# A change to a kernel

A Trainium2 kernel in Tile. Each change is traced through the code before it is run; then its result is given, and at the end why.

## The inputs

From the reference program:

~~~python
D_MODEL = 1024
BATCH = 1
SEQ = 256
DEPTH = 1
DEC_BATCH = 1
DEC_SEQ = 2048
PAST_LEN = 128
D_MIX = D_MODEL
HEAD_DIM = 64
N_Q_HEADS = (D_MIX // 2) // HEAD_DIM
N_KV_HEADS = 2
Q_PER_KV = N_Q_HEADS // N_KV_HEADS
D_ATTN = N_Q_HEADS * HEAD_DIM
D_KV = N_KV_HEADS * HEAD_DIM
D_LRU = D_MIX - D_ATTN
N_LRU_BLOCKS = 8
LRU_BLOCK = D_LRU // N_LRU_BLOCKS
LRU_C = 8.0
CONV_W = 4
CONV_PAD = (2, 1)
D_IN = D_ATTN + 2 * D_KV + 2 * D_LRU
D_FF = 4 * D_MODEL
GRID_W = 64
ROPE_HALF = HEAD_DIM // 2
ROPE_THETA = 10000.0
Q_BLOCK = 128
EPS = 1e-6
kernel_name = "hymba_rglru_axial_gqa_encoder"
_drawn_inputs = setup_inputs
def setup_inputs(seed: int = 0) -> dict:
    key = jax.random.key(seed)
    ks = jax.random.split(key, 20)
    f32 = jnp.float32
    def nrm(k, shape, scale):
        return jax.random.normal(k, shape, f32) * scale
    a0 = jax.random.uniform(ks[12], (DEPTH, 2, D_LRU), f32, minval=0.9, maxval=0.999)
    return {
        "x_prompt": nrm(ks[0], (BATCH, SEQ, D_MODEL), 1.0),
        "x_sample": nrm(ks[1], (DEC_BATCH, DEC_SEQ, D_MODEL), 1.0),
        "norm_mix_g": 1.0 + nrm(ks[2], (DEPTH, D_MODEL), 0.02),
        "w_in": nrm(ks[3], (DEPTH, D_MODEL, D_IN), D_MODEL ** -0.5),
        "q_norm_g": 1.0 + nrm(ks[4], (DEPTH, HEAD_DIM), 0.02),
        "k_norm_g": 1.0 + nrm(ks[5], (DEPTH, HEAD_DIM), 0.02),
        "conv_w": nrm(ks[6], (DEPTH, CONV_W, D_LRU), CONV_W ** -0.5),
        "conv_b": nrm(ks[7], (DEPTH, D_LRU), 0.01),
        "lru_wa": nrm(ks[8], (DEPTH, 2, N_LRU_BLOCKS, LRU_BLOCK, LRU_BLOCK), LRU_BLOCK ** -0.5),
        "lru_ba": nrm(ks[9], (DEPTH, 2, D_LRU), 0.01),
        "lru_wx": nrm(ks[10], (DEPTH, 2, N_LRU_BLOCKS, LRU_BLOCK, LRU_BLOCK), LRU_BLOCK ** -0.5),
        "lru_bx": nrm(ks[11], (DEPTH, 2, D_LRU), 0.01),
        "lru_lambda": jnp.log(a0) - jnp.log1p(-a0),
        "w_out": nrm(ks[13], (DEPTH, D_MIX, D_MODEL), D_MIX ** -0.5),
        "norm_mlp_g": 1.0 + nrm(ks[14], (DEPTH, D_MODEL), 0.02),
        "w_up": nrm(ks[15], (DEPTH, D_MODEL, D_FF), D_MODEL ** -0.5),
        "w_down": nrm(ks[16], (DEPTH, D_FF, D_MODEL), D_FF ** -0.5),
        "norm_final_g": 1.0 + nrm(ks[17], (D_MODEL,), 0.02),
    }
def setup_inputs(seed=0):
    import zlib
    import numpy as np
    out = dict(_drawn_inputs(seed))
    spreads = {}
    factors = {'norm_mix_g': 4.647,
     'q_norm_g': 8.0,
     'k_norm_g': 8.0,
     'lru_ba': 36.691,
     'lru_bx': 33.948,
     'norm_mlp_g': 10.885,
     'norm_final_g': 8.213,
     'conv_b': 6.241}
    for name, (base, spread) in spreads.items():
        noise = np.random.default_rng([zlib.crc32(name.encode()), seed]).standard_normal(out[name].shape)
        drawn = base * np.exp(spread * noise) if base else spread * noise
        out[name] = __import__('jax').numpy.asarray(drawn.astype(out[name].dtype))
    for name, factor in factors.items():
        out[name] = (out[name] * factor).astype(out[name].dtype)
    return out
~~~

## The kernel

This version passes the check below. Parts that the changes do not touch are left out, as marked.

~~~python
import itertools
import math
from contextlib import ExitStack
import numpy as np
import concourse.bass as bass
import concourse.tile as tile
from concourse import mybir
from concourse._compat import with_exitstack
from concourse.masks import make_identity
F32 = mybir.dt.float32
FR = mybir.dt.float32r
AF = mybir.ActivationFunctionType
ALU = mybir.AluOpType
AX = mybir.AxisListType
PSUM = bass.MemoryType.PSUM
P = 128
D = 1024
KC = D // P
SEQ = 256
DEC = 2048
T = SEQ + DEC
NT = 512
EPS = 1e-6
NFF = 32
G = 4
NG = NFF // G
RAW_AT = 13
EVERY = 5
LRU_EVERY = 1
EVAC = 300
REST_PACE = 8
ORDER_S = [0, 6, 1, 10, 7, 2, 11, 8, 3, 12, 9, 13, 4, 5]
ORDER_T = [6, 4, 5, 7, 0, 1, 8, 2, 3, 9, 10, 11, 12, 13]
AHEAD = [4, 3, 3]
WBUFS = [3, 3, 3]
POOL_SUB = 3
PA_AT = 2
PA_END = 12
SWAP16 = [(i + 16) % 32 for i in range(32)]
V_GMIX, V_GMLP, V_GFIN = 0, 8, 16
V_QG, V_QGS, V_KG, V_KGS = 24, 25, 26, 27
V_CW, V_CB = 28, 44
V_BA, V_BX, V_LAM = 48, 56, 64
NV = 72
def f32(ap):
    return ap.bitcast(F32)
class Ticks:
    def __init__(self):
        self.active = []
    def spawn(self, g):
        self.active.append(g)
        return g
    def tick(self):
        for g in list(self.active):
            if next(g, self) is self:
                self.active.remove(g)
    def drain(self):
        while self.active:
            self.tick()
@with_exitstack
def trunk(ctx, tc, xT, w_in, w_out, w_up, w_down, vecs, wa, wx, cos, sin, outT):
# ... lines 62 to 67 left out
    gtt = nc.gpsimd.tensor_tensor
    scan = nc.vector.tensor_tensor_scan
    load = nc.sync.dma_start
    store = nc.sync.dma_start
    def loadr(out, src):
        load(f32(out), src)
    ticks = Ticks()
    tick, spawn = ticks.tick, ticks.spawn
    const = ctx.enter_context(tc.tile_pool(name="const", bufs=1))
    dram = ctx.enter_context(tc.tile_pool(name="dram", bufs=1, space=bass.MemoryType.DRAM))
    def dtile(shape, name):
        return dram.tile(shape, F32, name=name, tag=name)
    def ctile(shape, name, dt=F32):
        return const.tile(shape, dt, name=name, tag=name)
    vec = ctile([P, NV], "vec")
    load(vec, vecs)
    def vcol(i):
        return vec[:, i:i + 1]
# ... lines 86 to 91 left out
    segs = [("p", 0, SEQ)] + [(f"s{i}", SEQ + NT * i, NT) for i in range(4)]
# ... lines 93 to 96 left out
    r_d = {r: dtile([4, 2, P, n], f"r_d{r}") for r, n in (("p", SEQ), ("s", DEC))}
    gel_d = {r: dtile([4, P, n], f"gel_d{r}") for r, n in (("p", SEQ), ("s", DEC))}
    sp_d = [[dtile([P, DEC], f"sp{i}_d{c}") for i in range(3)] for c in range(4)]
    hb_d = [dtile([P, DEC], f"hb_d{c}") for c in range(4)]
    x2_d = {r: dtile([8, P, n], f"x2_d{r}") for r, _, n in segs}
    class WStream:
        def __init__(self, pool, srcs, saved, ahead, bufs, copy, sub):
            self.pool, self.srcs, self.ahead, self.copy, self.sub = pool, srcs, ahead, copy, sub
            self.saved = saved
            self.bufs = dict(zip(("wf", "wh", "wl"), bufs))
            self.at = [0, 0, 0]
            self.f, self.h, self.l = {}, {}, {}
            self.kept = {}
        def _tile(self, tag, dt, i):
            return self.pool.tile([P, 512], dt, tag=tag, name=f"{tag}_{i}", bufs=self.bufs[tag])
        def load(self, end):
            while self.at[0] < end:
                i = self.at[0]
                hi, _, first = self.saved[i]
                if first or hi is None:
                    self.f[i] = self._tile("wf", F32, i)
                    load(self.f[i], self.srcs[i])
                self.at[0] += 1
        def advance(self, now):
            self.load(min(now + self.ahead[0], len(self.srcs)))
            for st, a in list(enumerate(self.ahead))[1:]:
                while self.at[st] < min(now + a, len(self.srcs)):
                    i = self.at[st]
                    if i in self.kept:
                        tile_ = self.kept[i][st - 1]
                    else:
                        tile_ = self._tile(("wh", "wl")[st - 1], FR, i)
                    hi, lo, first = self.saved[i]
                    if st == 1:
                        self.h[i] = tile_
                        if i in self.f:
                            self.copy(i)(tile_, self.f[i])
                            if first and hi is not None:
                                store(hi, f32(tile_))
                        else:
                            loadr(tile_, hi)
                    else:
                        self.l[i] = tile_
                        f = self.f.pop(i, None)
                        if first:
                            self.sub(i)(tile_, f, f32(self.h[i]), op=ALU.subtract)
                            store(lo, f32(tile_))
                        else:
                            loadr(tile_, lo)
                    self.at[st] += 1
        def __getitem__(self, ik):
            i, k = ik
            s = slice(P * k, P * k + P)
            return self.h[i][:, s], self.l[i][:, s]
    def faster(g, every):
        for i, _ in enumerate(g):
            if i % (every + 1) != every:
                yield
    def evac(dst, src, r):
        with tc.high_priority(offset=EVAC):
            tt(dst, src, r, op=ALU.mult)
    def halves(src):
        return [src[:, 0:512], src[:, 512:1024]]
    def mm3(ps, wh, wl, xh, xl, first, last):
        mm(ps, wh, xh, start=first, stop=False)
        mm(ps, wh, xl, start=False, stop=False)
        mm(ps, wl, xh, start=False, stop=last)
    def rsqrt_newton(ps, r, w, mul):
        act(r, ps, AF.Abs_reciprocal_sqrt, bias=eps)
        mul(w, r, r, op=ALU.mult)
        stt(out=w, in0=ps, scalar=EPS, in1=w, op0=ALU.add, op1=ALU.mult)
        stt(out=r, in0=w, scalar=3.0, in1=r, op0=ALU.subtract, op1=ALU.mult)
    order_s, order_t = ORDER_S, ORDER_T
    keys = [("i", m, e) for m in order_s + order_t for e in range(2)]
    n1 = len(keys)
    for _ in segs:
        for m in range(0, KC, 2):
            keys += [("o", m + e, b) for b in range(2) for e in range(2)]
        keys += [(step, e) for step in up_down() for e in range(2)]
    srcs, saved, scratch = [], [], {}
    for key in keys:
# ... lines 178 to 184 left out
        srcs.append(halves(w)[e])
        first = key not in scratch
        if first:
            scratch[key] = [dtile([P, 512], f"w{t}_d{len(scratch)}") if t == "l" or key[0] == "i" else None
                            for t in ("h", "l")]
        saved.append((*scratch[key], first))
    nb = (len(srcs) - n1) // len(segs)
    wp = ctx.enter_context(tc.tile_pool(name="w", bufs=1))
    ws = WStream(wp, srcs, saved, AHEAD, WBUFS, lambda i: nc.vector.tensor_copy if i < 6 else nc.scalar.copy,
                 lambda i: gtt if n1 <= i < n1 + nb and i % POOL_SUB else tt)
    ps_m = ctx.enter_context(tc.tile_pool(name="psm", bufs=1, space=PSUM))
    banks = [itertools.cycle(("m0", "m1", "m2"))]
    def mm_tile(name):
        return ps_m.tile([P, NT], F32, tag=next(banks[0]), name=name)
# ... lines 199 to 207 left out
    def load_keys(r, k1, k2, o, n):
        for k, i in ((k1[0:64], 0), (k1[64:128], 1), (k2[0:64], 0)):
            loadr(k[:, :, o:o + n], k_d[r][i, :, o:o + n].rearrange("(a p) n -> p a n", a=2))
    def load_cat(r, t0, n, up):
        cat = []
        for i in range(4):
            c4 = up.tile([P, G, n], FR, tag=f"u{i % 2}", name=f"cat{i}")
            src = a_d[r][:, i] if i < 2 else r_d["p" if r == "p" else "s"][:, i - 2, :, t0:t0 + n]
            loadr(c4, src.rearrange("c p n -> p c n"))
            cat.append(c4)
        return cat
    with ExitStack() as c1:
        hp = c1.enter_context(tc.tile_pool(name="h1", bufs=2))
        cp = c1.enter_context(tc.tile_pool(name="c1", bufs=1))
        xs_ = right.enter_context(ExitStack())
        xp = xs_.enter_context(tc.tile_pool(name="x1", bufs=KC, side="right"))
        sb = c1.enter_context(tc.tile_pool(name="s1", bufs=1))
        sl = c1.enter_context(tc.tile_pool(name="sl1", bufs=2))
        lr = c1.enter_context(tc.tile_pool(name="lru", bufs=1))
        ps_a = c1.enter_context(tc.tile_pool(name="psa1", bufs=1, space=PSUM))
        ps_g = c1.enter_context(tc.tile_pool(name="psg1", bufs=3, space=PSUM))
        ones_h = cp.tile([P, P], F32, name="ones_h")
        nc.vector.memset(ones_h, 0.0)
        nc.vector.memset(ones_h[0:64, 0:64], 1.0 / 64)
        nc.vector.memset(ones_h[64:128, 64:128], 1.0 / 64)
        def load_x(t0, n, xs):
            for k in range(KC):
                load(xs[k], xT[k * P:(k + 1) * P, t0:t0 + n])
            return xs
        def x_tiles(tag):
            return [xp.tile([P, NT], F32, tag=tag, name="x") for _ in range(KC)]
        def split(xs, hh, hl):
            for k in range(KC):
                act(hh[k], xs[k], AF.Identity, scale=vcol(V_GMIX + k))
                stt(out=hl[k], in0=xs[k], scalar=vcol(V_GMIX + k), in1=f32(hh[k]), op0=ALU.mult, op1=ALU.subtract)
                if k % 2:
                    yield
        def squares(xs, n):
            acc = sb.tile([P, NT], F32, tag="acc", name="acc")
            for k in range(KC):
                if k == 0:
                    act(acc[:, :n], xs[k], AF.Square)
                else:
                    s = sb.tile([P, NT], F32, tag="b", name="sq", bufs=3)
                    act(s[:, :n], xs[k], AF.Square)
                    gtt(acc[:, :n], acc[:, :n], s[:, :n], op=ALU.add)
                if k % 2:
                    yield
            return acc
        def roots(acc, n, r):
            ps = ps_a.tile([P, 2, NT], F32, tag="st", name="ps_n")
            mm(ps[:, 0, :n], ones_d, acc[:, :n], start=True, stop=True)
            yield
            w = sb.tile([P, NT], F32, tag="b", name="w1", bufs=3)
            rsqrt_newton(ps[:, 0, :n], r, w[:, :n], tt)
            ts(r, r, -0.5, None, op0=ALU.mult)
            yield
        def r_tile():
            return sb.tile([P, NT], F32, tag="r1", name="r1", bufs=2)
        def h_tiles():
            hs = [hp.tile([P, KC, NT], FR, tag=t, name=t) for t in ("hh", "hl")]
            return [[h[:, k, :] for k in range(KC)] for h in hs]
        LW = 1026
        sets = []
        h_p = [[], []]
        for i in range(2):
            for _ in range(KC // 2):
                t = xp.tile([P, NT], FR, tag="xa", name="hp")
                h_p[i] += [t[:, :SEQ], t[:, SEQ:]]
        h_s, r_s = [], []
        r_p = sb.tile([P, SEQ], F32, tag="rp", name="rp")
        xs_p = []
        for _ in range(2):
            t = sb.tile([P, 1024], F32, tag="a", name="x_p", bufs=2)
# ... lines 282 to 287 left out
        for tag in ("xc", "af", "ab", "vf"):
            t = lr.tile([P, LW], F32, tag=tag, name="x1")
# ... lines 290 to 306 left out
        for _ in start():
            pass
        CUT = 1022
# ... lines 310 to 317 left out
        for _ in range(4):
# ... lines 319 to 338 left out
        g_d = [[dtile([P, 512], f"g{t}_d{c}") for t in "hl"] for c in range(4)]
        gate_split = set()
        def load_gates(c):
            if c in gate_split:
                parts = [cp.tile([P, 2, 2, P], FR, tag=t, name=t, bufs=2) for t in ("wgh", "wgl")]
# ... lines 344 to 347 left out
            wgf = sl.tile([P, 512], F32, tag="gz", name="wgf", bufs=2).rearrange("p (g d n) -> p g d n", g=2, d=2)
# ... lines 349 to 353 left out
            wgh = cp.tile([P, 2, 2, P], FR, tag="wgh", name="wgh", bufs=2)
            act(wgh, wgf, AF.Copy)
            wgl = cp.tile([P, 2, 2, P], FR, tag="wgl", name="wgl", bufs=2)
# ... lines 357 to 360 left out
        def project(i, h, n):
            ps = mm_tile("ps_in")
            for k in range(KC):
                mm3(ps[:, :n], *ws[2 * i + k // 4, k % 4], h[0][k], h[1][k], k == 0, k == KC - 1)
                if k == 3:
                    tick()
            tick()
            return ps
        def do_gelu(dst, n, ps, r):
            y = sl.tile([P, NT], F32, tag="gy", name="gy", bufs=2)
            z = sl.tile([P, NT], F32, tag="gz", name="gz", bufs=2)
            evac(y[:, :n], ps[:, :n], r)
            act(z[:, :n], y[:, :n], AF.Square, scale=math.sqrt(0.044715))
            yield
            stt(out=z[:, :n], in0=z[:, :n], scalar=1.0, in1=y[:, :n], op0=ALU.add, op1=ALU.mult)
            yield
            act(z[:, :n], z[:, :n], AF.Tanh, scale=math.sqrt(2.0 / math.pi))
            yield
            stt(out=z[:, :n], in0=z[:, :n], scalar=1.0, in1=y[:, :n], op0=ALU.add, op1=ALU.mult)
            store(dst, z[:, :n])
        def do_qk(qs, g, m, pos, outs):
            ps = ps_a.tile([P, 2, NT], F32, tag="st", name="ps_q")
            w = qs[0].shape[1]
            pf = ps.rearrange("p a n -> p (a n)")[:, :w * len(qs)]
            for i, qq in enumerate(qs):
                s = sb.tile([P, NT], F32, tag="b", name="qs", bufs=3)
# ... lines 387 to 389 left out
            r = sb.tile([P, 1024], F32, tag="r", name="rq")
            act(r[:, :w * len(qs)], pf, AF.Abs_reciprocal_sqrt, bias=eps)
            for i, qq in enumerate(qs):
                sw = sb.tile([P, NT], F32, tag="b", name="qsw", bufs=3)
                nc.vector.stream_shuffle(sw[:, :w], qq, SWAP16)
                p0, pw = pos + (w * i if m > SEQ else 0), min(m, w)
                ct = sb.tile([P, NT], F32, tag="ct", name="ct")
                sn = sb.tile([P, NT], F32, tag="sn", name="sn")
# ... lines 398 to 404 left out
                t = sb.tile([P, NT], F32, tag="b", name="wq", bufs=3)
# ... lines 406 to 411 left out
                for o, ww, dh, dl in outs[i]:
                    qh = sl.tile([P, NT], FR, tag="xh", name="qh", bufs=2)
                    act(qh[:, :ww], qq[:, o:o + ww], AF.Copy)
                    ql = sl.tile([P, NT], FR, tag="xl", name="ql", bufs=2)
# ... lines 416 to 419 left out
        def do_v(r, t0, n, ps, root):
            v = sl.tile([P, NT], F32, tag="gy", name="v", bufs=2)
            evac(v[:, :n], ps[:, :n], root)
            yield
            pt = ps_g.tile([P, NT], F32, tag="g", name="pt")
# ... lines 425 to 428 left out
            for o in range(0, n // P, 2):
                vt = sl.tile([P, NT], FR, tag="xh", name="vt", bufs=2)
# ... lines 431 to 438 left out
        def lru_gates(gates, xb, xc, gt, o, m, c):
# ... lines 440 to 443 left out
            xh = sl.tile([P, NT], FR, tag="xh", name="xh", bufs=2)
            act(xh[:, :m], xc[:, o:o + m], AF.Copy)
            xl = sl.tile([P, NT], FR, tag="xl", name="xl", bufs=2)
            gtt(xl[:, :m], xc[:, o:o + m], f32(xh[:, :m]), op=ALU.subtract)
            yield
            for d in range(2):
                for g in range(2):
                    ps = ps_g.tile([P, NT], F32, tag="g", name="ps_g")
                    mm3(ps[:, :m], gates[0][:, g, d, :], gates[1][:, g, d, :], xh[:, :m], xl[:, :m], True, True)
                    gi = 8 * g + 4 * d + c
                    act(gt[g][d][:, o:o + m], ps[:, :m], AF.Tanh, scale=0.5, bias=hba[:, gi:gi + 1])
# ... lines 455 to 457 left out
        def lru(pieces, groups, w, done, gen):
            xc, af, ab, vf, vb = [lr.tile([P, LW], F32, tag=t, name=t) for t in ("xc", "af", "ab", "vf", "vb")]
            s2 = lr.tile([P, 2, LW], F32, tag="s2", name="s2")
            sf, sb_ = s2[:, 0, :], s2[:, 1, :]
            left = {}
            for (xb, o, m, c) in pieces:
                if c not in gate_w:
                    while any(g in ticks.active for g in left.get(c - 2, ())):
                        yield
                    gate_w[c] = load_gates(c)
                g = lru_gates(gate_w[c], xb, xc, [[af, ab], [vf, vb]], o, m, c)
                next(g)
                convs[gen] -= 1
                left.setdefault(c, []).append(spawn(g))
                yield
            while any(g in ticks.active for l in left.values() for g in l):
                yield
            for (a, s, v, d) in ((af, sf, vf, 0), (ab, sb_, vb, 1)):
# ... lines 476 to 482 left out
            for (a, s, v) in ((af, sf, vf), (ab, sb_, vb)):
                stt(out=s[:, :w], in0=a[:, :w], scalar=1.0, in1=s[:, :w], op0=ALU.add, op1=ALU.mult)
                gtt(s[:, :w], s[:, :w], v[:, :w], op=ALU.mult)
            yield
            for (o, m, c, carry) in groups:
                scan(sf[:, o:o + m], af[:, o:o + m], sf[:, o:o + m], 0.0 if carry is None else carry,
                     op0=ALU.mult, op1=ALU.add)
            done += [ab, sb_, sf]
        def lru_prompt(xb):
            done = []
            gate_w.clear()
            yield from lru([(xb[c], SEQ * c, SEQ, c) for c in range(4)],
                           [(SEQ * c, SEQ, c, None) for c in range(4)], 4 * SEQ, done, 0)
            while len(gelus["p"]) < 4 or any(g in ticks.active for g in gelus["p"]):
                yield
            for c in range(4):
                ge = sb.tile([P, NT], F32, tag="b", name="ge", bufs=3)
                load(ge[:, :SEQ], gel_d["p"][c])
                lru_out(sl, r_d["p"][c], ge[:, :SEQ], *[t[:, SEQ * c:SEQ * c + SEQ] for t in done], 0.0)
                yield
        def lru_sample(c, xb, hf, gen):
            gate_w.pop(c, None)
            mine = cuts[2:] if hf else cuts[:2]
            t0 = mine[0][0]
            n = sum(m for _, m in mine)
            done = []
            yield from lru([(xb[:, o - t0:], o - t0, m, c) for o, m in mine],
                           [(0, n, c, cfw[:, c:c + 1] if hf else None)], n, done, gen)
            if hf == 0:
                nc.vector.tensor_copy(cfw[:, c:c + 1], done[2][:, n - 1:n])
            for d, t in zip(sp_d[c], done):
                store(d[:, t0:t0 + n], t[:, :n])
        def lru_out(pool, dst, ge, ab, ub, hf, init):
            scan(ub[:, ::-1], ab[:, ::-1], ub[:, ::-1], init, op0=ALU.mult, op1=ALU.add)
            gated(pool, ("xh", "xl"), dst, ge, ub, hf)
        def gated(pool, tags, dst, ge, ub, hf):
            w = ge.shape[1]
            gtt(hf, hf, ub, op=ALU.add)
            stt(out=hf, in0=hf, scalar=0.5, in1=ge, op0=ALU.mult, op1=ALU.mult)
            rh = pool.tile([P, NT], FR, tag=tags[0], name="rh", bufs=2)
            act(rh[:, :w], hf, AF.Copy)
            rl = pool.tile([P, NT], FR, tag=tags[1], name="rl", bufs=2)
            tt(rl[:, :w], hf, f32(rh[:, :w]), op=ALU.subtract)
            store(dst[0], f32(rh[:, :w]))
            store(dst[1], f32(rl[:, :w]))
        def attention_p(heads):
            def xa(name, dt=FR):
                return xp.tile([P, NT], dt, tag="xa", name=name)
            k1, k2, vv = [xp.tile([P, NT], FR, tag="xb", name=t) for t in ("k1p", "k2p", "vvp")]
# ... lines 532 to 534 left out
            nc.gpsimd.memset(f32(k2[64:65]), 1.0)
            loadr(vv, v_d["p"])
            yield
            for j in heads:
                o_sb = xp.tile([P, NT], F32, tag="xb", name="osbp")
                accs = []
                for kv in range(2):
                    rows = slice(64 * kv, 64 * kv + 64)
                    other = slice(64 - 64 * kv, 128 - 64 * kv)
                    qd, ql = xa("qdp"), xa("qlp")[0:65]
                    for t, i in ((qd[0:64], 0), (qd[64:128], 0), (ql[0:64], 1)):
                        loadr(t.rearrange("p (j n) -> p j n", j=2), q_d["p"][j:j + 2, i, rows, :].rearrange("j p n -> p j n"))
                    yield
                    mx = sb.tile([P, 4], F32, tag="mxp", name="mxp", bufs=2)
                    for i in range(0, 4, 2):
                        s = ps_m.tile([P, NT], F32, tag="m2", name="s_mxp")
                        for e in range(2):
                            mm(s[:, e * SEQ:(e + 1) * SEQ], qd[:, (i + e) * P:(i + e + 1) * P], k1[:, kv, :],
                               start=True, stop=True)
                        nc.vector.tensor_reduce(mx[:, i:i + 2], s.rearrange("p (e n) -> p e n", e=2), axis=AX.X, op=ALU.max)
                    yield
                    pm = ps_m.tile([P, NT], F32, tag="m2", name="pmp")
# ... lines 557 to 561 left out
                    for c in range(2):
                        ks = slice(c * P, (c + 1) * P)
                        s = ps_m.tile([P, NT], F32, tag="m2", name="s_tp")
                        mm(s, k1[:, kv, ks], qd, start=True, stop=False)
                        mm(s, k2[0:65, kv, ks], ql, start=False, stop=True)
                        pf = xa("pfp", F32)
                        act(pf, s, AF.Exp)
                        ph = xa("php")
                        act(ph, pf, AF.Copy)
                        pl = xa("plp")
                        tt(pl, pf, f32(ph), op=ALU.subtract)
                        pfs.append(pf)
                        parts += [(c, ph), (c, pl)]
                    gtt(pfs[1], pfs[0], pfs[1], op=ALU.add)
                    yield
                    po = ps_m.tile([P, NT], F32, tag="m2", name="pop")
# ... lines 578 to 582 left out
                    ah, al = [xp.tile([P, NT], FR, tag="xb", name=t) for t in ("ahp", "alp")]
# ... lines 584 to 587 left out
                pden = ps_m.tile([P, NT], F32, tag="m2", name="pdenp")
# ... lines 589 to 599 left out
        XW = 1036
# ... lines 601 to 605 left out
        def lru_worker():
            while queue or not closed:
                if queue:
                    yield from queue.pop(0)
                yield
        spawn(lru_worker())
        def enter(xs, t):
            while not sets:
                yield
            sets.pop(0)
            h = h_tiles()
            yield from split(xs, *h)
            h_s.append(h)
            acc = yield from squares(xs, NT)
            r = r_tile()
            yield from roots(acc, NT, r)
            r_s.append(r)
        entering = []
        def enter_all():
            while len(h_s) < 4:
                while not entering:
                    yield
                xs, t = entering.pop(0)
                yield from enter(xs, t)
# ... lines 630 to 632 left out
        for hf in range(2):
# ... lines 634 to 636 left out
            for ii, m in enumerate((order_s, order_t)[hf]):
# ... lines 638 to 647 left out
                if hf == 1 and ii == PA_END:
# ... lines 649 to 652 left out
                    u_p2 = right.enter_context(tc.tile_pool(name="up2", bufs=2, side="right"))
                    h_p2 = right.enter_context(tc.tile_pool(name="hp2", bufs=1, side="right"))
                    cat = load_cat("p", 0, SEQ, u_p2)
                if 6 <= m < 10:
# ... lines 657 to 660 left out
                    xb = lr.tile([P, XW], F32, tag="xb", name="xb", bufs=2)
# ... lines 662 to 668 left out
                if m <= 4:
                    qs = sb.tile([P, 1024], F32, tag="a", name="qk", bufs=2)
                for r, t, t0 in tiles:
                    if t is None:
                        ps = project(i, h_p, SEQ)
                        root = r_p
                        if 6 <= m < 10:
                            x = xp.tile([P, NT], F32, tag="xb", name="xb_p")
# ... lines 677 to 687 left out
                        elif m == 4:
                            k = xp.tile([P, NT], F32, tag="xb", name="k_p")[:, :SEQ]
                            evac(k, ps[:, :SEQ], root)
                            qk_p.append(spawn(do_qk([k], qkg[:, 2:4], SEQ, 0, [[(0, SEQ, k_d["p"][0], k_d["p"][1])]])))
                        else:
                            if m % 2 == 0:
                                q_p.append(xp.tile([P, NT], F32, tag="xb", name="q_p"))
# ... lines 695 to 736 left out
    with ExitStack() as c2:
        banks[0] = itertools.cycle(("m0", "m1"))
        sm = c2.enter_context(tc.tile_pool(name="m2", bufs=1))
        kvp = c2.enter_context(tc.tile_pool(name="kv", bufs=1))
        qp = c2.enter_context(tc.tile_pool(name="q2", bufs=2))
        pp = c2.enter_context(tc.tile_pool(name="p2", bufs=3))
        sb = c2.enter_context(tc.tile_pool(name="s2", bufs=2))
        ps_s = c2.enter_context(tc.tile_pool(name="pss", bufs=2, space=PSUM))
        ps_x = c2.enter_context(tc.tile_pool(name="psx", bufs=1, space=PSUM))
        kv_s = [kvp.tile([P, 2, DEC], FR, tag="k1", name="k1"), kvp.tile([65, 2, DEC], FR, tag="k2", name="k2"),
                kvp.tile([P, DEC // P, 320], FR, tag="vv", name="vv2")]
        nc.gpsimd.memset(f32(kv_s[1][64:65]), 1.0)
        nc.gpsimd.memset(f32(kv_s[2][:, :, 128:192]), 1.0)
        def load_kv():
            for o in range(0, DEC, NT):
                load_keys("s", *kv_s[:2], o, NT)
                yield
            for o in range(0, DEC // P, 4):
                for kv in range(2):
                    loadr(kv_s[2][:, o:o + 4, 192 * kv:192 * kv + P], v_d["s"][:, o:o + 4, kv])
                yield
        units = []
        for r, _, _ in segs[1:]:
# ... lines 760 to 764 left out
        def qview(ap, nj):
            return ap.rearrange("p (j n) -> p j n", j=nj) if nj > 1 else ap
        def load_q(u):
            _, _, _, q, _, nj = units[u]
            qd = qp.tile([P, NT], FR, tag="qd", name="qd", bufs=3)
            loadr(qview(qd[0:64], nj), q[0])
            loadr(qview(qd[64:128], nj), q[0])
            return qd
        def load_ql(u):
            _, _, _, q, _, nj = units[u]
            ql = qp.tile([65, NT], FR, tag="ql", name="ql2")
            loadr(qview(ql[0:64], nj), q[1])
            return ql
        qt = {}
        def guard(u):
# ... lines 780 to 787 left out
            mx = sb.tile([P, 4, 4], F32, tag="mx", name="mx", bufs=2)
            for b in range(nb):
                for i in range(4):
                    s = ps_x.tile([P, NT], F32, tag="aux", name="s_mx", bufs=2)
# ... lines 792 to 795 left out
            if nb > 1:
                m4 = sb.tile([P, 4], F32, tag="m4", name="m4", bufs=2)
                nc.vector.tensor_reduce(m4, mx[:, :, :nb], axis=AX.X, op=ALU.max)
            yield
            pm = ps_x.tile([P, NT], F32, tag="aux", name="pm", bufs=2)
# ... lines 801 to 803 left out
        def finish(u, accs, o_sb, sd):
            _, _, _, _, out, nj = units[u]
            pden = ps_x.tile([P, NT], F32, tag="aux", name="pden", bufs=2)
            for i, (hv, a) in enumerate(accs):
                mm(pden, hv, a, start=i == 0, stop=i == 3)
            rc = sb.tile([P, NT], F32, tag="sh", name="rc", bufs=1)
# ... lines 810 to 816 left out
            oh = sb.tile([P, NT], FR, tag="dh", name="oh", bufs=2)
            act(oh, o_sb, AF.Copy)
            ol = sb.tile([P, NT], FR, tag="dl", name="ol", bufs=2)
# ... lines 820 to 823 left out
        finished = []
        finals = []
        pair = []
        def combine(u, po, pq, acc):
# ... lines 828 to 830 left out
            if kv == 0:
                pair[:] = [sb.tile([P, NT], F32, tag="osb", name="osb", bufs=1),
                           sb.tile([P, NT], F32, tag="sd", name="sd", bufs=1), []]
            o_sb, sd, accs = pair
            sh = sb.tile([P, NT], F32, tag="sh", name="sh", bufs=1)
# ... lines 836 to 840 left out
            ah = sb.tile([P, NT], FR, tag="dh", name="dh", bufs=2)
            act(ah, acc, AF.Copy)
            al = sb.tile([P, NT], FR, tag="dl", name="dl", bufs=2)
# ... lines 844 to 848 left out
        LAG = 3
        def attention():
# ... lines 851 to 854 left out
            for u, (kvt, nk, kv, _, _, _) in enumerate(units):
                nkc = nk // P
                k1, k2, vv = kvt
                qd, ql = qt.pop(u)
                g = guard(u + 1) if u + 1 < len(units) else iter(())
                acc = sb.tile([P, NT], F32, tag="acc2", name="acc2", bufs=2)
                po = ps_x.tile([P, NT], F32, tag="o", name="po")
                pq = ps_m.tile([P, NT], F32, tag="m2", name="pq")
                tail.append(values(u, po, pq, acc, vv, kv, nkc, qd, ql, k1, k2))
                i = 0
                while i < nkc or g is not None:
                    i += 1
                    if g is not None and next(g, tail) is tail:
                        g = None
                    for v in list(tail):
                        if next(v, tail) is tail:
                            tail.remove(v)
                    yield
            while tail:
                for v in list(tail):
                    if next(v, tail) is tail:
                        tail.remove(v)
                yield
        def values(u, po, pq, acc, vv, kv, nkc, qd, ql, k1, k2):
            p = {}
            whole, part = 192 * kv, 64 + 64 * kv
            for c in range(nkc + LAG):
                if c < nkc:
                    ks = slice(c * P, (c + 1) * P)
                    s = ps_s.tile([P, NT], F32, tag="s", name="s_t")
                    mm(s, k1[:, kv, ks], qd, start=True, stop=False)
                    mm(s, k2[:, kv, ks], ql, start=False, stop=True)
                if c >= LAG:
                    i = c - LAG
                    ph, pl = p.pop(i)
                    mm(po, vv[:, i, whole:whole + P], ph, start=i == 0, stop=i == nkc - 1)
                    mm(pq, vv[:, i, part:part + P], pl, start=i == 0, stop=i == nkc - 1)
                if c < nkc:
                    act(s, s, AF.Exp)
                    ph = pp.tile([P, NT], FR, tag="ph", name="ph", bufs=LAG + 1)
                    act(ph, s, AF.Copy)
                    pl = pp.tile([P, NT], FR, tag="pl", name="pl", bufs=LAG)
                    tt(pl, s, f32(ph), op=ALU.subtract)
                    if c == 1:
                        gtt(acc, f32(p[0][0]), f32(ph), op=ALU.add)
                    elif c > 1:
                        gtt(acc, acc, f32(ph), op=ALU.add)
                    p[c] = (ph, pl)
                yield
            yield from combine(u, po, pq, acc)
        def mean_sq(acc, n):
            ps = ps_x.tile([P, NT], F32, tag="aux", name="ps_st", bufs=2)
            mm(ps[:, :n], ones_d, acc[:, :n], start=True, stop=True)
            return ps
        def sum_sq(acc, m, src, n):
            if m == 0:
                act(acc[:, :n], src, AF.Square)
            else:
                s = sm.tile([P, NT], F32, tag="ev", name="sq", bufs=2)
                act(s[:, :n], src, AF.Square)
                gtt(acc[:, :n], acc[:, :n], s[:, :n], op=ALU.add)
        at = itertools.count(n1)
        def out_evac(r, m, t0, n, ps, hh, hl, acc):
            x = sm.tile([P, NT], F32, tag="xr", name="xr", bufs=2)
            load(x[:, :n], xT[m * P:(m + 1) * P, t0:t0 + n])
            tt(x[:, :n], x[:, :n], ps[:, :n], op=ALU.add)
            act(hh[:, m, :n], x[:, :n], AF.Identity, scale=vcol(V_GMLP + m))
            stt(out=hl[:, m, :n], in0=x[:, :n], scalar=vcol(V_GMLP + m), in1=f32(hh[:, m, :n]),
                op0=ALU.mult, op1=ALU.subtract)
            store(x2_d[r][m], x[:, :n])
            sum_sq(acc, m, x[:, :n], n)
            if m == KC - 1:
                yield
                ps = mean_sq(acc, n)
                yield
                r2 = acc
                ts(r2[:, :n], ps[:, :n], EPS, None, op0=ALU.add)
                for o in range(0, n, P):
                    nc.vector.reciprocal(r2[:, o:o + P], r2[:, o:o + P])
                    yield
        def up_evac(ps, n, uh, ul, f):
            e = sm.tile([P, NT], F32, tag="ev", name="rl2", bufs=2)
            act(e[:, :n], ps[:, :n], AF.Relu)
            act(uh[:, f, :n], e[:, :n], AF.Square)
            gtt(e[:, :n], e[:, :n], e[:, :n], op=ALU.mult)
            yield
            tt(ul[:, f, :n], e[:, :n], f32(uh[:, f, :n]), op=ALU.subtract)
        def final(r, t0, n, ys, r2):
            acc = sm.tile([P, NT], F32, tag="accf", name="accf", bufs=1)
            for m in range(KC):
                y = ys[m]
                x = sm.tile([P, NT], F32, tag="xr", name="x2r", bufs=2)
                load(x[:, :n], x2_d[r][m])
                gtt(y[:, :n], y[:, :n], r2[:, :n], op=ALU.mult)
                gtt(y[:, :n], y[:, :n], x[:, :n], op=ALU.add)
                yield
                sum_sq(acc, m, y[:, :n], n)
            yield
            ps = mean_sq(acc, n)
            yield
            rr = sm.tile([P, NT], F32, tag="accf", name="r3", bufs=1)
            w = sm.tile([P, NT], F32, tag="ev", name="w3", bufs=2)
            rsqrt_newton(ps[:, :n], rr[:, :n], w[:, :n], tt)
            yield
            for m in range(KC):
                y = ys[m]
                stt(out=y[:, :n], in0=y[:, :n], scalar=gfin[:, m:m + 1], in1=rr[:, :n], op0=ALU.mult, op1=ALU.mult)
                store(outT[m * P:(m + 1) * P, t0:t0 + n], y[:, :n])
                if m % 2:
                    yield
        def last_prepare(r, n, y, m, r2):
            x = sm.tile([P, NT], F32, tag="xr", name="x2r", bufs=2)
            load(x[:, :n], x2_d[r][m])
            gtt(y[:, :n], y[:, :n], r2[:, :n], op=ALU.mult)
            yield
            gtt(y[:, :n], y[:, :n], x[:, :n], op=ALU.add)
        def last_add(y, s, m, ps, r2, sq):
            z = sm.tile([P, NT], F32, tag="ev", name="zl", bufs=2)[:, s]
# ... lines 973 to 978 left out
            if 0 < m < KC - 2:
                gtt(sq[:, s], sq[:, s], z, op=ALU.add)
            if m == KC - 2:
                act(cbuf, y[:, 0:1], AF.Abs_reciprocal_sqrt)
            nc.scalar.mul(y[:, s], y[:, s], gfin[:, m:m + 1])
            return z
        def last_end(t0, s, ys, sums):
            yield
            ps = ps_x.tile([P, NT], F32, tag="aux", name="ps_f", bufs=2)[:, s]
            for i, t in enumerate(sums):
                mm(ps, ones_d, t, start=i == 0, stop=i == 2)
            yield
            rr = sm.tile([P, NT], F32, tag="xr", name="rl", bufs=2)[:, s]
            w = sm.tile([P, NT], F32, tag="xr", name="wl", bufs=2)[:, s]
            rsqrt_newton(ps, rr, w, tt)
            yield
            for m in range(KC):
                (gtt if m % 3 == 2 else tt)(ys[m][:, s], ys[m][:, s], rr, op=ALU.mult)
                store(outT[m * P:(m + 1) * P, t0 + s.start:t0 + s.stop], ys[m][:, s])
                if m % 2:
                    yield
        def mlp(r, t0, n, hp, up, yp, cat, last=False):
            hh = hp.tile([P, KC, n], FR, tag="hh", name="h2h")
            hl = hp.tile([P, KC, n], FR, tag="hl", name="h2l")
            acc = sm.tile([P, NT], F32, tag="r2", name="accm", bufs=1)
            for m in range(0, KC, 2):
                pss = [mm_tile("ps_o") for _ in range(2)]
                for b in range(2):
                    for e in range(2):
                        i = next(at)
                        ws.advance(i)
                        for k in range(4):
                            mm3(pss[e][:, :n], *ws[i, k], cat[2 * b][:, k, :n], cat[2 * b + 1][:, k, :n],
                                b == 0 and k == 0, b == 1 and k == 3)
                        tick()
                        if b == 1:
                            spawn(out_evac(r, m + e, t0, n, pss[e], hh, hl, acc))
            ys = [yp.tile([P, n], F32, tag="y", name=f"y{m}") for m in range(KC)]
            us = {}
            for kind, g, f in up_down():
                if kind == "u":
                    if f == 0:
                        us[g] = (up.tile([P, G, n], FR, tag="u0", name="uh"), up.tile([P, G, n], FR, tag="u1", name="ul"))
                    ps = mm_tile("ps_u")
                    for b in range(2):
                        i = next(at)
                        ws.advance(i)
                        for k in range(4):
                            mm3(ps[:, :n], *ws[i, k], hh[:, 4 * b + k, :n], hl[:, 4 * b + k, :n],
                                b + k == 0, b == 1 and k == 3)
                        tick()
                    spawn(up_evac(ps, n, *us[g], f))
                elif not (last and g == NG - 1):
                    uh, ul = us[g]
                    for e in range(2):
                        i = next(at)
                        ws.advance(i)
                        ps = mm_tile("ps_d")
                        for k in range(G):
                            mm3(ps[:, :n], *ws[i, k], uh[:, k, :n], ul[:, k, :n], k == 0, k == G - 1)
                        tick()
                        y = ys[2 * f + e]
                        if g == 0:
                            act(y[:, :n], ps[:, :n], AF.Copy)
                        else:
                            tt(y[:, :n], y[:, :n], ps[:, :n], op=ALU.add)
                            if last and g == NG - 2:
                                spawn(last_prepare(r, n, y, 2 * f + e, acc))
            if last:
                uh, ul = us[NG - 1]
                for o in range(0, n, n // 2):
                    s = slice(o, o + n // 2)
                    sq = sm.tile([P, NT], F32, tag="accf", name="sql", bufs=1)
                    sums = []
                    for m in range(KC):
                        i = len(srcs) - KC + m
                        ws.advance(i)
                        ps = mm_tile("ps_d")[:, s]
                        for k in range(G):
                            mm3(ps, *ws[i, k], uh[:, k, s], ul[:, k, s], k == 0, k == G - 1)
                        tick()
                        sums.append(last_add(ys[m], s, m, ps, acc, sq))
                    spawn(last_end(t0, s, ys, [sq[:, s]] + sums[-2:]))
            else:
                finals.append(spawn(final(r, t0, n, ys, acc)))
        def lru_back(ob):
            for c in range(4):
                init = 0.0
                for i in reversed(range(4)):
                    s = slice(NT * i, NT * i + NT)
                    ts_ = [ob.tile([P, NT], F32, tag=t, name=t, bufs=2) for t in ("ab", "ub", "hf", "ge")[:4 if i == 0 else 2]]
                    for d, t in zip(sp_d[c] + [gel_d["s"][c]], ts_):
                        load(t, d[:, s])
                    ab, ub = ts_[:2]
                    yield
                    if i:
                        scan(ub[:, ::-1], ab[:, ::-1], ub[:, ::-1], init, op0=ALU.mult, op1=ALU.add)
                        store(hb_d[c][:, s], ub)
                    else:
                        lru_out(ob, r_d["s"][c, :, :, s], ts_[3], ab, ub, ts_[2], init)
                    init = ub[:, 0:1]
                    yield
        def lru_rest():
            for i in range(1, 4):
                for c in range(4):
                    s = slice(NT * i, NT * i + NT)
                    ub, hf = [sm.tile([P, NT], F32, tag="xr", name=t, bufs=2) for t in ("ubr", "hfr")]
                    ge = sm.tile([P, NT], F32, tag="ev", name="ger", bufs=2)
                    for t, d in ((ub, hb_d[c]), (hf, sp_d[c][2]), (ge, gel_d["s"][c])):
                        load(t, d[:, s])
                    yield
                    gated(sb, ("dh", "dl"), r_d["s"][c, :, :, s], ge, ub, hf)
                    for _ in range(REST_PACE):
                        yield
        for m in range(KC):
            ws.kept[len(srcs) - KC + m] = [t.rearrange("p a n -> p (a n)")[:, NT * m:NT * m + NT] for t in kv_s[::2]]
        spawn(load_kv())
        spawn(faster(attention(), EVERY))
        with ExitStack() as c3:
            back = spawn(lru_back(c3.enter_context(tc.tile_pool(name="back", bufs=2))))
            mlp(*segs[0], h_p2, u_p2, c3.enter_context(tc.tile_pool(name="yp2", bufs=8)), cat)
            while back in ticks.active or any(g in ticks.active for g in finals):
                tick()
        right.close()
        hp = c2.enter_context(tc.tile_pool(name="h2", bufs=1))
        yp = c2.enter_context(tc.tile_pool(name="y2", bufs=8))
        up = c2.enter_context(tc.tile_pool(name="u2", bufs=2))
        for b, (r, t0, n) in list(enumerate(segs))[1:]:
            while 8 * b - 1 not in finished:
                tick()
            cat = load_cat(r, t0 - SEQ, n, up)
            if b == 1:
                spawn(lru_rest())
            mlp(r, t0, n, hp, up, yp, cat, b == len(segs) - 1)
        ticks.drain()
def up_down():
    seq = []
    for g in range(NG):
        seq += [("u", g, f) for f in range(1 if g else 0, G)]
        down = [("d", g, m) for m in range(KC // 2)]
        if g + 1 < NG:
            seq.append(("u", g + 1, 0))
        if g + 2 == NG:
            held = down.pop()
        if g + 1 == NG:
            seq.append(held)
        seq += down
    return seq
def _constants():
    pos = np.arange(DEC)
# ... lines 1129 to 1133 left out
    for p in range(P):
# ... lines 1135 to 1137 left out
        sin[p] = np.sin(ang) * (-1.0 if d % 32 < 16 else 1.0)
    return cos, sin
def _layout(i):
    a = {k: np.asarray(v) for k, v in i.items()}
# ... lines 1142 to 1144 left out
    perm = np.concatenate(qcols + [np.arange(512, D + 768)])
    out = {"xT": x.T}
    out["w_in"] = w[:, perm].reshape(KC, P, 14, P).transpose(2, 1, 0, 3).reshape(14, P, D)
    rperm = np.concatenate(qcols + [np.arange(512, D)])
# ... lines 1149 to 1152 left out
    qg = np.tile(a["q_norm_g"][0], 2)
    kg = np.tile(a["k_norm_g"][0], 2)
# ... lines 1155 to 1163 left out
    out["cos"], out["sin"] = _constants()
    return {k: np.ascontiguousarray(v) for k, v in out.items()}
_INS = ["xT", "w_in", "w_out", "w_up", "w_down", "vecs", "wa", "wx", "cos", "sin"]
def kernel(**inputs):
# ... lines 1168 to 1172 left out
    for name in _INS:
        arrays[f"in_{name}_dram"] = lay[name]
        args.append(nc.dram_tensor(f"in_{name}_dram", lay[name].shape, mybir.dt.from_np(lay[name].dtype),
                                   kind="ExternalInput").ap())
    args.append(nc.dram_tensor("out_0_dram", (D, T), F32, kind="ExternalOutput").ap())
# ... lines 1178 to 1183 left out
~~~

## The check

Each version is built for the chip and then run in the instruction-level simulator with its race detector on. The run must end, and the outputs must be finite and agree with the reference within bounds. A version can fail by a data race, a semaphore race, a deadlock, NaN or inf, wrong values, a read of memory that it has not written, or a refusal by the build. The simulator fills memory that was never written with NaN and refuses most reads of bytes that still belong to an earlier tile. Tile gives a tile its slot at its first write; tiles of one tag take their slots in the order in which the code first writes them, while other ready work may be reordered; a deadlock over slots is found when the kernel is built.

## Change 1, to the kernel above

~~~diff
--- before.py
+++ after.py
@@ -208,14 +208,14 @@
     def load_keys(r, k1, k2, o, n):
         for k, i in ((k1[0:64], 0), (k1[64:128], 1), (k2[0:64], 0)):
             loadr(k[:, :, o:o + n], k_d[r][i, :, o:o + n].rearrange("(a p) n -> p a n", a=2))
-    def load_cat(r, t0, n, up):
+    def load_cat(r, t0, n, up, late=()):
         cat = []
-        for i in range(4):
+        for i in range(4 - len(late)):
             c4 = up.tile([P, G, n], FR, tag=f"u{i % 2}", name=f"cat{i}")
             src = a_d[r][:, i] if i < 2 else r_d["p" if r == "p" else "s"][:, i - 2, :, t0:t0 + n]
             loadr(c4, src.rearrange("c p n -> p c n"))
-            cat.append(c4)
-        return cat
+            cat.append([c4[:, k, :] for k in range(G)])
+        return cat + list(late)
     with ExitStack() as c1:
         hp = c1.enter_context(tc.tile_pool(name="h1", bufs=2))
         cp = c1.enter_context(tc.tile_pool(name="c1", bufs=1))
@@ -514,10 +514,10 @@
                 store(d[:, t0:t0 + n], t[:, :n])
         def lru_out(pool, dst, ge, ab, ub, hf, init):
             scan(ub[:, ::-1], ab[:, ::-1], ub[:, ::-1], init, op0=ALU.mult, op1=ALU.add)
-            gated(pool, ("xh", "xl"), dst, ge, ub, hf)
-        def gated(pool, tags, dst, ge, ub, hf):
+            gtt(hf, hf, ub, op=ALU.add)
+            gated(pool, ("xh", "xl"), dst, ge, hf)
+        def gated(pool, tags, dst, ge, hf):
             w = ge.shape[1]
-            gtt(hf, hf, ub, op=ALU.add)
             stt(out=hf, in0=hf, scalar=0.5, in1=ge, op0=ALU.mult, op1=ALU.mult)
             rh = pool.tile([P, NT], FR, tag=tags[0], name="rh", bufs=2)
             act(rh[:, :w], hf, AF.Copy)
@@ -914,9 +914,7 @@
                 act(s[:, :n], src, AF.Square)
                 gtt(acc[:, :n], acc[:, :n], s[:, :n], op=ALU.add)
         at = itertools.count(n1)
-        def out_evac(r, m, t0, n, ps, hh, hl, acc):
-            x = sm.tile([P, NT], F32, tag="xr", name="xr", bufs=2)
-            load(x[:, :n], xT[m * P:(m + 1) * P, t0:t0 + n])
+        def out_evac(r, m, t0, n, ps, hh, hl, acc, x):
             tt(x[:, :n], x[:, :n], ps[:, :n], op=ALU.add)
             act(hh[:, m, :n], x[:, :n], AF.Identity, scale=vcol(V_GMLP + m))
             stt(out=hl[:, m, :n], in0=x[:, :n], scalar=vcol(V_GMLP + m), in1=f32(hh[:, m, :n]),
@@ -943,7 +941,7 @@
             acc = sm.tile([P, NT], F32, tag="accf", name="accf", bufs=1)
             for m in range(KC):
                 y = ys[m]
-                x = sm.tile([P, NT], F32, tag="xr", name="x2r", bufs=2)
+                x = sm.tile([P, NT], F32, tag="ev", name="x2r", bufs=2)
                 load(x[:, :n], x2_d[r][m])
                 gtt(y[:, :n], y[:, :n], r2[:, :n], op=ALU.mult)
                 gtt(y[:, :n], y[:, :n], x[:, :n], op=ALU.add)
@@ -963,7 +961,7 @@
                 if m % 2:
                     yield
         def last_prepare(r, n, y, m, r2):
-            x = sm.tile([P, NT], F32, tag="xr", name="x2r", bufs=2)
+            x = sm.tile([P, NT], F32, tag="ev", name="x2r", bufs=2)
             load(x[:, :n], x2_d[r][m])
             gtt(y[:, :n], y[:, :n], r2[:, :n], op=ALU.mult)
             yield
@@ -1003,16 +1001,21 @@
             acc = sm.tile([P, NT], F32, tag="r2", name="accm", bufs=1)
             for m in range(0, KC, 2):
                 pss = [mm_tile("ps_o") for _ in range(2)]
+                xs = [sm.tile([P, NT], F32, tag="xr", name="xr", bufs=2) for _ in range(2)]
+                for e in range(2):
+                    load(xs[e][:, :n], xT[(m + e) * P:(m + e + 1) * P, t0:t0 + n])
                 for b in range(2):
                     for e in range(2):
                         i = next(at)
                         ws.advance(i)
                         for k in range(4):
-                            mm3(pss[e][:, :n], *ws[i, k], cat[2 * b][:, k, :n], cat[2 * b + 1][:, k, :n],
+                            mm3(pss[e][:, :n], *ws[i, k], cat[2 * b][k], cat[2 * b + 1][k],
                                 b == 0 and k == 0, b == 1 and k == 3)
                         tick()
                         if b == 1:
-                            spawn(out_evac(r, m + e, t0, n, pss[e], hh, hl, acc))
+                            g = out_evac(r, m + e, t0, n, pss[e], hh, hl, acc, xs[e])
+                            if next(g, g) is not g:
+                                spawn(g)
             ys = [yp.tile([P, n], F32, tag="y", name=f"y{m}") for m in range(KC)]
             us = {}
             for kind, g, f in up_down():
@@ -1061,6 +1064,17 @@
                     spawn(last_end(t0, s, ys, [sq[:, s]] + sums[-2:]))
             else:
                 finals.append(spawn(final(r, t0, n, ys, acc)))
+        late = []
+        def early(r, t0, n):
+            while len(finished) < len(units) // 2:
+                yield
+            tiles = [pp.tile([P, NT], FR, tag="ph", name="cath", bufs=LAG + 1) for _ in range(G)]
+            tiles += [pp.tile([P, NT], FR, tag="pl", name="catl", bufs=LAG) for _ in range(LAG)]
+            tiles += [qp.tile([P, NT], FR, tag="qd", name="catl", bufs=3)]
+            for i in range(2):
+                for k in range(G):
+                    loadr(tiles[G * i + k], r_d["s"][k, i, :, t0 - SEQ:t0 - SEQ + n])
+            late.extend((tiles[:G], tiles[G:]))
         def lru_back(ob):
             for c in range(4):
                 init = 0.0
@@ -1082,12 +1096,13 @@
             for i in range(1, 4):
                 for c in range(4):
                     s = slice(NT * i, NT * i + NT)
-                    ub, hf = [sm.tile([P, NT], F32, tag="xr", name=t, bufs=2) for t in ("ubr", "hfr")]
+                    ub, hf = [sm.tile([P, NT], F32, tag="ev", name=t, bufs=2) for t in ("ubr", "hfr")]
+                    for t, d in ((ub, hb_d[c]), (hf, sp_d[c][2])):
+                        load(t, d[:, s])
+                    gtt(hf, hf, ub, op=ALU.add)
                     ge = sm.tile([P, NT], F32, tag="ev", name="ger", bufs=2)
-                    for t, d in ((ub, hb_d[c]), (hf, sp_d[c][2]), (ge, gel_d["s"][c])):
-                        load(t, d[:, s])
-                    yield
-                    gated(sb, ("dh", "dl"), r_d["s"][c, :, :, s], ge, ub, hf)
+                    load(ge, gel_d["s"][c][:, s])
+                    gated(sb, ("dh", "dl"), r_d["s"][c, :, :, s], ge, hf)
                     for _ in range(REST_PACE):
                         yield
         for m in range(KC):
@@ -1106,7 +1121,9 @@
         for b, (r, t0, n) in list(enumerate(segs))[1:]:
             while 8 * b - 1 not in finished:
                 tick()
-            cat = load_cat(r, t0 - SEQ, n, up)
+            cat = load_cat(r, t0 - SEQ, n, up, late)
+            if b == len(segs) - 2:
+                spawn(early(*segs[-1]))
             if b == 1:
                 spawn(lru_rest())
             mlp(r, t0, n, hp, up, yp, cat, b == len(segs) - 1)
~~~

### Trace

1. Hunks in order.
   - `load_cat` gains `late`, loads `4 - len(late)` tiles (tags u0/u1) and returns lists of per-k slices.
   - The sum `gtt(hf, hf, ub)` moves from `gated` into `lru_out`.
   - `out_evac` takes `x` from its caller and no longer allocates or loads it.
   - `final` and `last_prepare` move `x2r` from tag "xr" to "ev" (both bufs=2).
   - `mlp` allocates two "xr" tiles per pair, loads them early, indexes `cat[..][k]`, and runs `out_evac` with `next(g, g)` at once.
   - `early` is new: 4 "ph", 3 "pl" and 1 "qd" tiles filled from `r_d["s"]`.
   - `lru_rest` moves ub/hf to "ev", sums first, then loads ge.
   - The segment loop passes `late` and spawns `early` at b = 3.

2. `load_cat` shapes. For "p", n = 256: `c4[:, k, :]` is [P,256], and `late=()` gives `cat + []`, so four entries. For b = 1..3, `late` is empty and n = 512. The matmul formerly read `cat[2*b][:, k, :n]`, the same bytes. At b = 4 with `late` filled, i = 0,1 only are loaded, so `a_d` hi and lo become cat[0], cat[1], and `late` supplies cat[2], cat[3]. These are FR tiles of [P,512], handed over whole as `qd` is in `mm(s, k1[:, kv, ks], qd, ...)`. Legal moving operands.

3. Are hi and lo in the right places? Old source: `r_d[...][:, i - 2, :, t0:t0+n]`, so cat2 is index 0 and cat3 index 1, with the caller passing `t0 - SEQ`. In `early`, `tiles[G*i+k]` gets `r_d["s"][k, i, :, t0-SEQ:...]`; i = 0 fills tiles 0..3 (`tiles[:G]`), i = 1 fills 4..7. For segs[4], t0 = 1792, so columns 1536..2047 of DEC = 2048. In bounds, same values.

4. Do the tiles of `early` fit their tags? 4 of "ph" with bufs = LAG+1 = 4; 3 of "pl" with bufs 3; 1 of "qd" with bufs 3. If attention still wanted a "ph" afterwards, its write would wait on slots held until the last `mlp`, which itself waits for unit 31: a cycle. The guard is `len(finished) < len(units) // 2`. `8 * b - 1` with b = 4 names unit 31, so eight units a segment, 32 in all, giving 16. `finish(u, accs, o_sb, sd)` works on `pair`, renewed at `if kv == 0`, so one finish per two units fits 16 finishes, the last being unit 31. The append itself is in a left-out part of `finish` or `combine`. On this reading `early` passes its guard only when no unit remains to write "ph", "pl" or "qd"; the tiles' earlier readers are ordered by Tile.

5. Can `late` be unfilled at b = 4? `early` is spawned at b = 3, after attention, so it sits later in `ticks.active`. When the wait loop's tick makes attention finish unit 31, `early` runs in that same tick and extends `late`. Were `finish` run from a generator listed after `early`, `late` would be empty and `load_cat` would load all four itself; `early` would then fill unused tiles. Values are right both ways.

6. Is `r_d["s"]` written before `early` reads it? `lru_rest` is spawned at b = 1: 12 rounds, each resuming after 8 yields, about 96 ticks. One `mlp` ticks 16 + 32 + 64 = 112 times. All stores are traced during segment 1; `early` runs no earlier than segment 3. DRAM tiles are tracked by Tile, so the load follows the stores.

7. `gated` without the sum. `lru_out` does scan, sum, `gated(pool, ..., dst, ge, hf)`; `lru_rest` does its own sum. Both callers pass five arguments. The product `(hf+ub)*0.5*ge` is unchanged, and the gpsimd operands are SBUF.

8. `lru_rest` with three "ev" tiles over two slots: ub and hf take both, ge needs one. The sum is ub's last access and stands before the ge load: `gtt(hf, hf, ub, op=ALU.add)`. So ub's slot frees without ge. hf stays until `gated`, which needs ge, already served. No yield stands between, so no other "ev" tile enters the middle. An `up_evac` tile held across a yield is released by ops that need neither ub nor hf.

9. `out_evac` run at once. For m < 7 the generator ends on the first `next`, returns the default g, and is not spawned. For m = 7 it yields None, so it is spawned and does `mean_sq` later. acc additions keep the order m = 0..7. hh[7] and hl[7] are now traced before the first up matmul; before, they came before b = 1 of it. pss[e] is read only after its stop matmul, because the call follows the k loop.

10. "xr": the loads of pair 2 wait for pair 1's `tt`, `act`, `stt`, store and `sum_sq`, all traced by then. Remaining "xr" users are `last_end`'s rr and w, after every pair. No hold crosses back.

11. "r2" (bufs=1) against "ev" at b = 2..4 is the tight place. New acc is first written by `out_evac` m = 0 after tick 3, and must wait for the old acc, which `final` reads as r2. With no extra waiting ticks, `final` uses r2 for its m = 0 at tick 1 up to m = 7 at tick 8. `sum_sq` m = 1 (after tick 4) writes an "ev" tile whose reader `gtt(acc, acc, s)` waits for the new acc; m = 2 (after tick 7) writes a second. So both "ev" slots may be held before `final`'s s for m = 6 and x for m = 7 at tick 8. Does the release of old acc need that x?

12. It does not. The last reader of r2 is `gtt(y[:, :n], y[:, :n], r2[:, :n], op=ALU.mult)`, which takes y and r2 only; x enters in the following add. Thus y7*r2 is ready while x7 waits, the old acc is released, new acc is written by m = 0, s(m1) and s(m2) are consumed, and s(f6), x7 get slots. For x0..x6, s(m1) holds at most one slot; the other cycles through s(f) and x, each freed by ops on accf or y. Blocked gpsimd adds traced before y7*r2 need ready work to move ahead, which Tile's scheduling gives.

13. `last_prepare` on "ev": x for m = 6 crosses a yield into the first last half, and x for m = 7 crosses one inside it. Its release is `gtt(y, y, x)`, which depends on y and x alone. z6 and z7, held for `last_end`, come later in tag order, and x7's add is traced at m = 1 of that half. `last_add` is partly left out, but its z comes after. r2 is read after the reciprocals were traced.

14. Space: no tag is larger and no pool is added; "ev", "xr", "ph", "pl" and "qd" keep their bufs at 2 KiB a partition. Per the Trainium skill's SBUF page, operands at partition 0 with unit steps are legal here. DMAs touch only SBUF and DRAM, as the PSUM page requires.

15. Weighing: the riskiest new access is the reuse of "ph"/"pl" in `early`, closed by `while len(finished) < len(units) // 2` on the one-append-per-pair reading; next is the "ev" knot, closed by the r2 multiply not needing x. No fault was found; the remaining doubt is a slot deadlock at build. The forecast is a pass.

Verdict before the run: it passes the check (chance of passing: 81 in 100).

### Result

The version passed the check. It also gave the right result on a Trainium2 chip.

## Why change 1 passed

A near version deadlocked:

~~~text
DeadlockException: Deadlock detected!
Tile x2r_16937 (needed by I-16938, InstDMACopy from kernel.py::945) is waiting for a slot of tag 'xr' of pool 'm2' (bufs=2); all of that tag's slots are held by xr_16898, xr_16899.
Tile qd_17850 (needed by I-17851, InstDMACopy from kernel.py::73) is waiting for a slot of tag 'qd' (without tag= or offset=, a tile's tag is its name) of pool 'q2' (bufs=3); all of that tag's slots are held by qd_15999, qd_16572, qd_17225.
Tile ql2_17853 (needed by I-17854, InstDMACopy from kernel.py::73) is waiting for a slot of tag 'ql' of pool 'q2' (bufs=2); all of that tag's slots are held by ql2_16575, ql2_17228.
[cut]
~~~

From that version to this one (the hunks that bear on the fault; 3 others are left out):

~~~diff
--- before.py
+++ after.py
@@ -942,5 +942,5 @@
             for m in range(KC):
                 y = ys[m]
-                x = sm.tile([P, NT], F32, tag="xr", name="x2r", bufs=2)
+                x = sm.tile([P, NT], F32, tag="ev", name="x2r", bufs=2)
                 load(x[:, :n], x2_d[r][m])
                 gtt(y[:, :n], y[:, :n], r2[:, :n], op=ALU.mult)
~~~

The tightest place is a pair's two "xr" tiles, loaded before the pair's four ticks and held until `out_evac` has stored and squared them, while the previous segment's `final` still runs. What keeps it right is `x = sm.tile([P, NT], F32, tag="ev", name="x2r", bufs=2)` in `final`.

In the near version that line said "xr", and the message shows x2r_16937 waiting on xr_16898 and xr_16899. The pair is not named; likely it is one after the first. With no waiting ticks, pair m = 2, 3 holds both slots before tick 5. There `final` wants x2r for m = 4. Its square tile, tag "ev", comes in tick 6, but `out_evac` for m = 2 takes its own "ev" tile only after tick 7. Tag order puts that tile behind `final`'s, which needs x2r, which needs the slot that m = 2 or 3 releases only after its square. That is a cycle.

The waiting qd and ql2 fit this: later "aux" tiles queue behind `final`'s `mean_sq`.

Now x2r needs no "xr" slot, so the cycle has no edge back. The rule, first writes of one tag in code order, is Tile's; the message shows the held slots. The simulator and a chip both passed this version.

The trace in hindsight. The forecast was right. Steps 10 to 12 carry it: step 10 leaves only pair tiles and `last_end` on "xr", and step 12 shows old acc released without x. They did not spell out the cycle that the old tag gave.

Step 6 is false: "16 + 32 + 64 = 112 times". `tick()` stands inside `for b in range(2)`, so 32 up steps give 64 ticks, and the sum is 16 + 64 + 64 = 144. The order it argued holds with more room.

Step 4's append per pair rested on left-out lines, as it said, and step 13's z tiles on the cut part of `last_add`. The pass settles the slot doubt at build for this version; the exact tick of unit 31 remains unseen.

To carry over. When a load is moved earlier so that its tile is held across ticks, list every other tile of that tag first written meanwhile, and check through the order of the second tag whether the holder's release waits on one of them.
